# A change to a kernel

A Trainium2 kernel in Tile. Each change is traced through the code before it is run; then its result is given, and at the end why.

## The inputs

From the reference program:

~~~python
D_MODEL = 1024
BATCH = 1
SEQ = 512
DEPTH = 2
DEC_BATCH = 1
DEC_SEQ = 32
PAST_LEN = 1024
CHUNK = 64
N_A_LAYERS = DEPTH // 2
N_B_LAYERS = DEPTH - N_A_LAYERS
PLE_DIM = 256
D_FF = 2816
NORM_EPS = 1e-6
SSM_EXPAND = 2
D_INNER = SSM_EXPAND * D_MODEL
SSM_HEAD_DIM = 64
SSM_HEADS = D_INNER // SSM_HEAD_DIM
SSM_GROUPS = 4
SSM_HEADS_PER_GROUP = SSM_HEADS // SSM_GROUPS
D_STATE = 128
CONV_W = 4
CONV_DIM = D_INNER + 2 * SSM_GROUPS * D_STATE
IN_DIM = D_INNER + CONV_DIM + SSM_HEADS
SSD_CHUNK = CHUNK
SB_HEAD_DIM = 64
SB_HEADS = D_MODEL // SB_HEAD_DIM
SB_KV_HEADS = 4
SB_Q_PER_KV = SB_HEADS // SB_KV_HEADS
Q_BLOCK = 128
kernel_name = "yoco_mamba2_stickbreak_stream_step"
~~~

The reference program's inputs, by name, type and shape:

~~~text
x_prompt: float32 [1, 512, 1024]
x_sample: float32 [1, 32, 1024]
p_prompt: float32 [2, 1, 512, 256]
p_sample: float32 [2, 1, 32, 256]
state_ssm: float32 [1, 1, 32, 64, 128]
state_conv: float32 [1, 1, 3, 3072]
cache_k: float32 [1, 1024, 4, 64]
cache_v: float32 [1, 1024, 4, 64]
ffn_norm: float32 [2, 2, 1024]
ffn_w_gate: float32 [2, 2, 1024, 2816]
ffn_w_up: float32 [2, 2, 1024, 2816]
ffn_w_down: float32 [2, 2, 2816, 1024]
mix_norm: float32 [2, 1024]
ssm_w_in: float32 [1, 1024, 5152]
ssm_conv_w: float32 [1, 4, 3072]
ssm_conv_b: float32 [1, 3072]
ssm_dt_bias: float32 [1, 32]
ssm_a_log: float32 [1, 32]
ssm_d: float32 [1, 32]
ssm_norm: float32 [1, 2048]
ssm_w_out: float32 [1, 2048, 1024]
kv_norm: float32 [1024]
w_k: float32 [1024, 256]
w_v: float32 [1024, 256]
sb_w_q: float32 [1, 1024, 1024]
sb_w_o: float32 [1, 1024, 1024]
ple_norm: float32 [2, 1024]
ple_w_gate: float32 [2, 1024, 1024]
ple_w_proj: float32 [2, 256, 1024]
final_norm: float32 [1024]
~~~

## The kernel

This version passes the check below. Parts that the changes do not touch are left out, as marked.

~~~python
import concourse.bass as bass
import concourse.tile as tile
from concourse import mybir
F32 = mybir.dt.float32
F32R = mybir.dt.float32r
BF16 = mybir.dt.bfloat16
AF = mybir.ActivationFunctionType
ALU = mybir.AluOpType
P = 128
D = 1024
KC = D // P
TP = 512
TS = 32
T = TP + TS
H = T // 2
FF = 2816
NF = FF // P
GROUPS = ((0, 8), (8, 16), (16, 22))
NG = 4
NCH = 4
W = 547
SOFF = 515
PAST = 1024
EPS = 1e-6
BIG = -1.0e30
SP = 5
NORMS = {"f00": 0, "f01": 1, "f10": 2, "f11": 3, "m0": 4, "m1": 5, "kv": 6, "p0": 7, "p1": 8, "fin": 9}
def _body(tc, io):
    nc = tc.nc
    V, S, G, TE = nc.vector, nc.scalar, nc.gpsimd, nc.tensor
    from contextlib import ExitStack
    with ExitStack() as ctx:
        const = ctx.enter_context(tc.tile_pool(name="const", bufs=1))
        pool = ctx.enter_context(tc.tile_pool(name="pool", bufs=1))
        def halves(ap):
            return ap.rearrange("p (a b) -> p a b", a=2)
        xg = {}
        def open_xg():
            xg["st"] = ExitStack()
            xg["pool"] = xg["st"].enter_context(tc.tile_pool(name="xg", bufs=1, side="right", reuse_waits="tile"))
        open_xg()
        ctx.callback(lambda: xg["st"].close())
        gains = const.tile([P, 10, KC], F32, name="gains")
        nc.sync.dma_start(gains, io["gains"])
        x = [pool.tile([P, T], F32, tag=f"x{c}", name=f"x{c}") for c in range(KC)]
        vecs = const.tile([P, 24 * 4 + 24 + 16 + 16 + 2], F32, name="vecs")
# ... lines 47 to 53 left out
        hist = const.tile([P, 24, 3], F32, name="hist")
        nc.scalar.dma_start(hist, io["hist"])
        ones = const.tile([P, P], F32, name="ones")
        V.memset(ones, 1.0)
        epsb = const.tile([P, 1], F32, name="epsb")
        V.memset(epsb, EPS)
        ident = const.tile([P, P], F32, name="ident")
        G.affine_select(out=ident, in_=ones, compare_op=ALU.is_equal, fill=0.0, base=0, pattern=[[-1, P]], channel_multiplier=1)
        upper = const.tile([P, P], F32, name="upper")
        G.affine_select(out=upper, in_=ones, compare_op=ALU.is_ge, fill=0.0, base=0, pattern=[[1, P]], channel_multiplier=-1)
        identb = const.tile([P, P], BF16, name="identb")
        V.tensor_copy(identb, ident)
        def fetch_w(ap, n):
            raw = pool.tile([P, 1024], F32, tag="wraw", name="wraw", bufs=2)
            nc.sync.dma_start(raw[:, :n], ap)
            return raw
        def load_w(ap, n, eng=None, raw=None):
            if raw is None:
                raw = fetch_w(ap, n)
            hi = pool.tile([P, 1024], F32R, tag="whi", name="whi", bufs=2)
            S.activation(hi[:, :n], raw[:, :n], AF.Copy)
            lo = pool.tile([P, 1024], F32R, tag="wlo", name="wlo", bufs=2)
            (eng or V).tensor_tensor(out=lo[:, :n], in0=raw[:, :n], in1=hi[:, :n].bitcast(F32), op=ALU.subtract)
            return hi, lo
        def product(ps, wgt, xs, first=True, last=True, off=0):
            hi, lo = wgt
            n = len(xs)
            for k, (xh, xl) in enumerate(xs):
                wh = hi[:, off + k * P:off + (k + 1) * P]
                wl = lo[:, off + k * P:off + (k + 1) * P]
                steps = ((wh, xh), (wh, xl), (wl, xh))
                for j, (w, v) in enumerate(steps):
                    for a in range(2):
                        TE.matmul(ps[:, a, :H], w, v[:, a * H:(a + 1) * H],
                                  start=first and k == 0 and j == 0, stop=last and k == n - 1 and j == 2)
        def split(dst_hi, dst_lo, src):
            S.activation(dst_hi, src, AF.Copy)
            V.tensor_tensor(out=dst_lo, in0=src, in1=dst_hi.bitcast(F32), op=ALU.subtract)
# ... lines 92 to 96 left out
        class Norm:
            def __init__(self, name, ring=None, share=None):
                self.g = NORMS[name]
                self.name = name
                self.ring = ring
                self.share = share
                self.parts = [None] * KC
                self.acc = None
            def chunk(self, c):
                if self.ring is None:
                    h = xg["pool"].tile([P, T], F32R, tag=f"xh{c}", name=f"xh{c}")
                    l = xg["pool"].tile([P, T], F32R, tag=f"xl{c}", name=f"xl{c}")
                else:
                    h, l = self.ring()
                if self.share is None:
                    tag = "sq" if self.acc is not None else "acc"
                    sq = pool.tile([P, T], F32, tag=tag, name=tag, bufs=2 if tag == "sq" else 1)
# ... lines 114 to 121 left out
                self.parts[c] = (h, l)
            def scale(self, psum):
                if self.share is not None:
                    self.r = self.share.r
                else:
                    self.r = rsqrt_of(psum, [self.acc], D)
                return self.r
        def rsqrt_of(psum, accs, n, tag="r"):
# ... lines 130 to 133 left out
            y = pool.tile([P, T], F32, tag="sq", name="ry", bufs=2)
            S.activation(halves(y[:, :]), ps[:, :, :H], AF.Abs_reciprocal_sqrt, bias=epsb, scale=1.0 / n)
            m = pool.tile([P, T], F32, tag="sq", name="rm", bufs=2)
# ... lines 137 to 139 left out
            r = pool.tile([P, T], F32, tag=tag, name=tag)
            V.scalar_tensor_tensor(out=r, in0=m, scalar=1.5, in1=y, op0=ALU.add, op1=ALU.mult)
            return r
        def ffn(i, norm, after, psum, tmp, ring):
            r = None
            for lo_f, hi_f in GROUPS:
                hs = []
                for f in range(lo_f, hi_f):
# ... lines 148 to 156 left out
                    t = tmp.tile([P, T], F32, tag="ft", name="ft", bufs=2)
                    V.tensor_tensor(out=halves(t[:, :]), in0=pg[:, :, :H], in1=rv, op=ALU.mult)
                    S.activation(t, t, AF.Silu)
                    u = tmp.tile([P, T], F32, tag="fu", name="fu", bufs=2)
# ... lines 161 to 174 left out
        def ple_inputs(i, tmp):
            pr = tmp.tile([P, 2, T], F32, tag="plr", name="plr", bufs=1)
            nc.scalar.dma_start(pr, io["p"][i])
            ph = tmp.tile([P, 2, T], F32R, tag="plh", name="plh", bufs=1)
            pl = tmp.tile([P, 2, T], F32R, tag="pll", name="pll", bufs=1)
            split(ph, pl, pr)
            return [(ph[:, k, :], pl[:, k, :]) for k in range(2)]
        def ple(i, norm, after, psum, tmp):
            ps_in = ple_inputs(i, tmp)
            prj = tmp.tile([P, KC, T], F32, tag="plp", name="plp")
# ... lines 185 to 191 left out
            for m in range(KC):
# ... lines 193 to 197 left out
                t = tmp.tile([P, T], F32, tag="ft", name="ft", bufs=2)
# ... lines 199 to 203 left out
        def mamba(norm, after):
            with tc.tile_pool(name="mt", bufs=1, reuse_waits="tile") as tmp, \
                    tc.tile_pool(name="mp", bufs=2, space=bass.MemoryType.PSUM, reuse_waits="tile") as pm, \
                    tc.tile_pool(name="ma", bufs=4, space=bass.MemoryType.PSUM, reuse_waits="tile") as pa, \
                    tc.tile_pool(name="md", bufs=1, space=bass.MemoryType.DRAM) as pd:
                def psum():
                    return pm.tile([P, 2, 512], F32, tag="mm", name="mm")
                def aux():
                    return pa.tile([P, 512], F32, tag="aux", name="aux")
# ... lines 213 to 217 left out
                def hm(name, tag, bufs):
                    return tmp.tile([32, T], F32, tag=tag, name=name, bufs=bufs)
                acoef = const.tile([32, 1], F32, name="acoef")
# ... lines 221 to 254 left out
                acs_d = pd.tile([32, T], F32, name="acs_d")
                nc.scalar.dma_start(acs_d, acs)
                tok = tmp.tile([P, 5, 96], F32, tag="tok", name="tok")
# ... lines 258 to 262 left out
                cstate = tmp.tile([P, 24, 6], F32, tag="cstate", name="cstate")
                def conv_tile(j, unit, dst):
# ... lines 265 to 267 left out
                    u = tmp.tile([P, 550], F32, tag="cu", name="cu", bufs=2)
# ... lines 269 to 275 left out
                    cv = tmp.tile([P, W], F32, tag="cv", name="cv", bufs=2)
# ... lines 277 to 281 left out
                def in_proj(g):
                    o = {}
                    o["B"] = tmp.tile([P, W], F32, tag="B", name="B", bufs=2)
                    conv_tile(16 + g, 32 + g, o["B"])
                    o["C"] = tmp.tile([P, W], F32, tag="C", name="C", bufs=2)
                    conv_tile(20 + g, 36 + g, o["C"])
                    o["x"] = tmp.tile([P, 4, W], F32, tag="xs", name="xs", bufs=2)
                    for t in range(4):
                        conv_tile(4 * g + t, 16 + 4 * g + t, o["x"][:, t, :])
                    return o
                def in_proj_z(g):
                    z = tmp.tile([P, 4, T], F32, tag="z", name="z", bufs=1)
                    for t in range(4):
                        wgt = load_w(io["win"][4 * g + t], 1024)
                        ps = psum()
                        product(ps, wgt, norm.parts)
                        zt = tmp.tile([P, T], F32, tag="cv", name="zt", bufs=2)
                        V.tensor_tensor(out=halves(zt[:, :]), in0=ps[:, :, :H], in1=rv, op=ALU.mult)
                        S.activation(z[:, t, :], zt, AF.Silu)
                    return z
                def ssd(g, o):
                    y = tmp.tile([P, 4, T], F32, tag="y", name="y", bufs=1)
                    state = None
                    for c, (off, n) in enumerate(chunks):
# ... lines 306 to 308 left out
                        ab = tmp.tile([P, 8, n], F32, tag="ab", name="ab", bufs=2)
# ... lines 310 to 312 left out
                        cb = tmp.tile([P, P], F32, tag="cb", name="cb", bufs=1)
                        V.tensor_tensor(out=cb[:n, :n], in0=pc[:n, :n], in1=upper[:n, :n], op=ALU.mult)
                        ex = tmp.tile([P, 8, n], F32, tag="ex", name="ex", bufs=2)
# ... lines 316 to 322 left out
                        xd = tmp.tile([P, 8, 64], F32, tag="xd", name="xd", bufs=2)
                        V.tensor_tensor(out=xd[:n], in0=px[:n, :].rearrange("p (h d) -> p h d", d=64),
                                        in1=tok[:n, c, 32 + 8 * g:40 + 8 * g].unsqueeze(2).to_broadcast([n, 8, 64]), op=ALU.mult)
                        xw = tmp.tile([P, 8, 64], F32, tag="xw", name="xw", bufs=2)
# ... lines 327 to 330 left out
                        btok = tmp.tile([P, P], F32, tag="btok", name="btok", bufs=1)
                        V.tensor_copy(btok[:n, :], pb[:n, :P])
                        if sample:
                            state = tmp.tile([P, 8, 64], F32, tag="st", name="st", bufs=3)
                            nc.scalar.dma_start(state, io["ssm"][:, g * 512:(g + 1) * 512])
                        S.activation(ab, ab, AF.Exp)
                        fade = tmp.tile([P, 8, 1], F32, tag="fade", name="fade", bufs=2)
# ... lines 338 to 356 left out
                        new = tmp.tile([P, 8, 64], F32, tag="st", name="st", bufs=3)
# ... lines 358 to 369 left out
                def gnorm(g, y, z):
                    accs = []
                    for t in range(4):
                        (V if t % 2 else G).tensor_tensor(out=y[:, t, :], in0=y[:, t, :], in1=z[:, t, :], op=ALU.mult)
                        tag = "sq" if accs else "acc"
                        sq = pool.tile([P, T], F32, tag=tag, name=tag, bufs=2 if tag == "sq" else 1)
# ... lines 376 to 382 left out
                    for t in range(4):
                        V.scalar_tensor_tensor(out=y[:, t, :], in0=y[:, t, :], scalar=ssmg[:, 4 * g + t:4 * g + t + 1], in1=rg,
                                               op0=ALU.mult, op1=ALU.mult)
                        h = tmp.tile([P, T], F32R, tag="yh", name="yh", bufs=4)
                        l = tmp.tile([P, T], F32R, tag="yl", name="yl", bufs=4)
                        split(h, l, y[:, t, :])
                        parts.append((h, l))
                    return parts
                def out_proj(g, parts):
                    for m in range(KC):
                        if m % 2 == 0:
                            wgt = load_w(io["wout"][g, m // 2], 1024)
                        ps = psum()
                        product(ps, wgt, parts, off=(m % 2) * 512)
                        V.tensor_tensor(out=halves(x[m][:, :]), in0=ps[:, :, :H], in1=halves(x[m][:, :]), op=ALU.add)
                        if g == NG - 1:
                            after(m)
                cur = in_proj(0)
                waiting = None
                for g in range(NG):
                    y = ssd(g, cur)
                    if g + 1 < NG:
                        cur = in_proj(g + 1)
                    if waiting is not None:
                        out_proj(g - 1, waiting)
                    waiting = gnorm(g, y, in_proj_z(g))
                out_proj(NG - 1, waiting)
                nc.scalar.dma_start(io["conv"], cstate)
        def keys(norm, psum, tmp, kvp):
            kT, vT, vtok, kk, kl = [], [], [], [], []
            r = None
            for a in range(2):
                for which, lst in ((0, kT), (1, vT)):
# ... lines 416 to 420 left out
                    t = (tmp if which else kvp).tile([P, T], F32, tag=f"kv{which}{a}", name=f"kv{which}{a}")
# ... lines 422 to 424 left out
            for a in range(2):
                both = []
                low = kvp.tile([P, TP], F32R, name=f"kl{a}")
                for b in range(2):
                    own, other = slice(64 * b, 64 * b + 64), slice(64 - 64 * b, 128 - 64 * b)
                    t = kvp.tile([P, TP], F32R, name=f"kk{a}{b}")
                    S.activation(t[own, :], kT[a][own, :TP], AF.Copy)
                    V.tensor_tensor(out=low[own, :], in0=kT[a][own, :TP], in1=t[own, :].bitcast(F32), op=ALU.subtract)
                    S.activation(t[other, :], kT[a][own, :TP], AF.Copy)
                    both.append(t)
                kk.append(both)
                kl.append(low)
            for blk in range(5):
                n = P if blk < 4 else TS
                ps = psum()
                for a in range(2):
                    TE.transpose(ps[:n, 0, a * P:(a + 1) * P], vT[a][:, blk * P:blk * P + n], ident)
                t = kvp.tile([P, 256], F32, name=f"vt{blk}")
                V.tensor_copy(t[:n, :], ps[:n, 0, :256])
                vtok.append(t)
            return kT, kk, kl, vtok
        def attention(norm, after, kT, kk, kl, vtok):
            with ExitStack() as keep, \
                    tc.tile_pool(name="ap", bufs=1, space=bass.MemoryType.PSUM, reuse_waits="tile") as pp:
                qp = keep.enter_context(tc.tile_pool(name="aq", bufs=1, reuse_waits="tile"))
                def psum(tag="mm"):
                    return pp.tile([P, 2, 512], F32, tag=tag, name=tag, bufs=2 if tag == "z" else 1)
                qT = [qp.tile([P, 4, T], F32, name=f"qT{a}") for a in range(2)]
                def queries(a):
                    for c in range(4 * a, 4 * a + 4):
                        wgt = load_w(io["wq"][c], 1024)
                        ps = psum("z" if c in (1, 2) else "mm")
                        product(ps, wgt, norm.parts)
                        if c == 0:
                            norm.scale(lambda: psum("z"))
                        V.scalar_tensor_tensor(out=halves(qT[a][:, c % 4, :]), in0=ps[:, :, :H], scalar=0.125,
                                               in1=halves(norm.r[:, :]), op0=ALU.mult, op1=ALU.mult)
                def mix(a, tmp, tags):
                    parts = []
                    for e in range(4):
                        h = tmp.tile([P, T], F32R, name=f"oh{a}{e}")
                        l = tmp.tile([P, T], F32R, name=f"ol{a}{e}")
                        for i in range(2):
                            cols = slice(i * H, (i + 1) * H)
                            split(h[:, cols], l[:, cols], qT[a][:, e, cols])
                        parts.append((h, l))
                    for m in range(KC):
                        wgt = load_w(io["wo"][m, :, 512 * a:512 * a + 512], 512)
                        ps = psum(tags[m % len(tags)])
                        product(ps, wgt, parts)
                        V.tensor_tensor(out=halves(x[m][:, :]), in0=ps[:, :, :H], in1=halves(x[m][:, :]), op=ALU.add)
                        if a == 1:
                            after(m)
                with tc.tile_pool(name="at", bufs=1, reuse_waits="tile") as tmp:
                    ntri = tmp.tile([P, P], F32R, name="ntri")
                    nones = tmp.tile([P, P], F32R, name="nones")
                    tri = tmp.tile([P, P], F32, name="tri")
# ... lines 482 to 484 left out
                    mask = tmp.tile([P, 4, P], BF16, name="mask")
                    G.memset(mask, 0.0)
                    G.affine_select(out=mask, in_=mask, compare_op=ALU.is_gt, fill=BIG, base=0, pattern=[[0, 4], [1, P]], channel_multiplier=-1)
                    masks = tmp.tile([TS, 8, TS], BF16, name="masks")
                    G.memset(masks, 0.0)
                    G.affine_select(out=masks, in_=masks, compare_op=ALU.is_gt, fill=BIG, base=0, pattern=[[0, 8], [1, TS]], channel_multiplier=-1)
                    mask = mask[:, :, :].rearrange("p a b -> p (a b)")
                    masks = masks[:, :, :].rearrange("p a b -> p (a b)")
                    def query_parts(a):
                        qq = []
                        for b in range(2):
                            own, other = slice(64 * b, 64 * b + 64), slice(64 - 64 * b, 128 - 64 * b)
                            t = tmp.tile([P, 4, TP], F32R, tag=f"qq{b}", name=f"qq{b}")
                            for e in range(4):
                                S.activation(t[own, e, :], qT[a][own, e, :TP], AF.Copy)
                                V.tensor_tensor(out=t[other, e, :], in0=qT[a][own, e, :TP], in1=t[own, e, :].bitcast(F32), op=ALU.subtract)
                            qq.append(t)
                        return qq
                    turn = [0]
                    def softplus(t, z):
                        turn[0] += 1
                        if turn[0] % 2:
                            S.activation(t, z, AF.Abs)
                            S.activation(t, t, AF.Exp, scale=-1.0)
                            S.activation(t, t, AF.Ln, bias=1.0)
                            V.scalar_tensor_tensor(out=t, in0=z, scalar=0.0, in1=t, op0=ALU.max, op1=ALU.add)
                        else:
                            V.tensor_scalar(t, z, 40.0, None, op0=ALU.min)
                            S.activation(t, t, AF.Exp)
                            S.activation(t, t, AF.Ln, bias=1.0)
                            V.tensor_tensor(out=t, in0=z, in1=t, op=ALU.max)
                    def parts_tile(width):
                        return (tmp.tile([P, 2, width], F32R, tag="sh", name="sh", bufs=SP),
                                tmp.tile([P, 2, width], F32R, tag="sl", name="sl", bufs=SP))
                    def halve(sh, sl, t):
                        G.tensor_scalar(sh, t, 1.0, 0.0, op0=ALU.mult, op1=ALU.add)
                        V.tensor_tensor(out=sl, in0=t, in1=sh.bitcast(F32), op=ALU.subtract)
                    def add(out, lhsT, rhs, start=False, stop=False):
                        TE.matmul(out, lhsT, rhs, start=start, stop=stop, skip_group_check=True)
                    def cum(out, n, b, later, sh, sl):
                        for n2, h2, l2 in later:
                            add(out, nones[:n2, :n], h2[:n2, b, :])
                            add(out, nones[:n2, :n], l2[:n2, b, :])
                        add(out, ntri[:n, :n], sh[:n, b, :])
                        add(out, ntri[:n, :n], sl[:n, b, :], stop=True)
                    def prompt(a, qb, qq):
                        later = []
                        po = pp.tile([P, 512], F32, tag="o", name="o", bufs=2)
                        cols = slice(qb * P, (qb + 1) * P)
                        for kb in range(qb, -1, -1):
                            keys = slice(kb * P, (kb + 1) * P)
                            ps = psum("z")
                            sh, sl = parts_tile(512)
                            at = tmp.tile([P, 2, 512], F32, tag="at", name="at", bufs=2)
                            for b in range(2):
                                rows = slice(64 * b, 64 * b + 64)
                                z = ps[:, b, :]
                                zq = z.rearrange("p (e q) -> p e q", e=4)
                                add(zq, kk[a][b][:, keys], qq[b][:, :, cols], start=True)
                                add(zq, kl[a][rows, keys], qq[b][rows, :, cols])
                                if kb == qb:
                                    add(z, identb, mask)
                                t = tmp.tile([P, 512], F32, tag="zt", name="zt", bufs=3)
                                softplus(t, z)
                                halve(sh[:, b, :], sl[:, b, :], t)
                            for b in range(2):
                                cum(ps[:, b, :], P, b, later, sh, sl)
                                S.activation(at[:, b, :], ps[:, b, :], AF.Exp)
                            later.append((P, sh, sl))
                            for b in range(2):
                                kv = 2 * a + b
                                add(po[64 * b:64 * b + 64, :], vtok[kb][:, kv * 64:kv * 64 + 64], at[:, b, :],
                                    start=kb == qb, stop=kb == 0)
                        V.tensor_copy(qT[a][:, :, cols], po[:, :].rearrange("p (e q) -> p e q", e=4))
                    def sample(ax):
                        later = []
                        po = pp.tile([P, 512], F32, tag="o", name="o", bufs=2)
                        run = ax.tile([P, 2, 256], F32, name="run")
                        G.memset(run, 0.0)
                        for kb in range(PAST // P, -1, -1):
                            new = kb == PAST // P
                            n = TS if new else P
                            if not new:
                                kc = ax.tile([P, 2, P], F32, tag="kc", name="kc", bufs=3)
                                nc.scalar.dma_start(kc, io["kc"][:, :, kb * P:(kb + 1) * P])
                                vc = ax.tile([P, 256], F32, tag="vc", name="vc", bufs=3)
                                nc.scalar.dma_start(vc, io["vc"][:, kb, :])
                            ps = psum("z")
                            for a in range(2):
                                for b in range(2):
                                    rows = slice(64 * b, 64 * b + 64)
                                    key = kT[a][rows, TP:T] if new else kc[rows, a, :]
                                    add(ps[:n, b, a * P:(a + 1) * P].rearrange("p (e q) -> p e q", e=4), key, qT[a][rows, :, TP:T], start=a == 0)
                            if new:
                                for b in range(2):
                                    add(ps[:n, b, :256], identb[:n, :n], masks)
                            z = ps[:n, :, :256]
                            t = tmp.tile([P, 2, 256], F32, tag="zt", name="zt", bufs=3)
                            softplus(t[:n], z)
                            sh, sl = parts_tile(256)
                            halve(sh[:n], sl[:n], t[:n])
                            for b in range(2):
                                cum(ps[:n, b, :256], n, b, later, sh, sl)
                            at = tmp.tile([P, 2, 256], F32, tag="at", name="at", bufs=2)
                            S.activation(at[:n], z, AF.Exp)
                            if kb > 0:
                                G.tensor_tensor(out=run[:n], in0=run[:n], in1=t[:n], op=ALU.add)
                                rh, rl = parts_tile(256)
                                halve(rh, rl, run)
                                later = [(P, rh, rl)]
                            for a in range(2):
                                for b in range(2):
                                    kv = 2 * a + b
                                    vv = vtok[4][:TS, kv * 64:kv * 64 + 64] if new else vc[:, kv * 64:kv * 64 + 64]
                                    add(po[64 * b:64 * b + 64, a * P:(a + 1) * P], vv, at[:n, b, a * P:(a + 1) * P],
                                        start=new and a == 0, stop=kb == 0)
                        for a in range(2):
                            V.tensor_copy(qT[a][:, :, TP:T], po[:, a * P:(a + 1) * P].rearrange("p (e q) -> p e q", e=4))
                    queries(0)
                    tc.keep_in_program_order(S.preload_act_table_set("natural_log_exp_and_others"))
                    qq = query_parts(0)
                    for qb in (3, 0, 2, 1):
                        prompt(0, qb, qq)
                    queries(1)
                    xg["st"].close()
                    with tc.tile_pool(name="ax", bufs=1, reuse_waits="tile") as ax:
                        sample(ax)
                        qq = query_parts(1)
                        for qb in (3, 0, 2, 1):
                            prompt(1, qb, qq)
                        mix(0, ax, ("mm",))
                open_xg()
                op = keep.enter_context(tc.tile_pool(name="ao", bufs=1, reuse_waits="tile"))
                mix(1, op, ("mm", "z", "z"))
        def phase():
            st = ExitStack()
            tmp = st.enter_context(tc.tile_pool(name="ff", bufs=1, reuse_waits="tile"))
            pp = st.enter_context(tc.tile_pool(name="fp", bufs=4, space=bass.MemoryType.PSUM, reuse_waits="tile"))
            def psum():
                return pp.tile([P, 2, 512], F32, tag="mm", name="mm")
            def ring():
                return (tmp.tile([P, T], F32R, tag="hh", name="hh", bufs=12),
                        tmp.tile([P, T], F32R, tag="hl", name="hl", bufs=12))
            return st, psum, tmp, ring
        n00 = Norm("f00")
        for c in range(KC):
            n00.chunk(c)
        st, psum, tmp, ring = phase()
        nm0 = Norm("m0")
        ffn(0, n00, nm0.chunk, psum, tmp, ring)
        st.close()
        n01 = Norm("f01")
        mamba(nm0, n01.chunk)
        kvp = ctx.enter_context(tc.tile_pool(name="kvp", bufs=1, reuse_waits="tile"))
        st, psum, tmp, ring = phase()
        np0 = Norm("p0", ring=ring)
        ffn(1, n01, np0.chunk, psum, tmp, ring)
# ... lines 642 to 652 left out
        st, psum, tmp, ring = phase()
# ... lines 654 to 656 left out
        def last(c):
            tag = "sq" if fin["acc"] is not None else "acc"
            sq = pool.tile([P, T], F32, tag=tag, name=tag, bufs=2 if tag == "sq" else 1)
            S.activation(sq, x[c], AF.Square)
            if fin["acc"] is None:
                fin["acc"] = sq
            else:
                V.tensor_tensor(out=fin["acc"], in0=fin["acc"], in1=sq, op=ALU.add)
        ple(1, np1, last, psum, tmp)
        r = rsqrt_of(psum, [fin["acc"]], D)
        for c in range(KC):
            o = tmp.tile([P, T], F32, tag="out", name="out", bufs=4)
# ... lines 669 to 671 left out
def kernel(**inputs):
# ... lines 673 to 675 left out
    g = {k: np.asarray(v) for k, v in inputs.items()}
    def units(w):
        k, m = w.shape
        return w.reshape(k // P, P, m // P, P).transpose(2, 1, 0, 3).reshape(m // P, P, k)
    def rows(v):
        v = v.reshape(v.shape[:-1] + (v.shape[-1] // P, P))
        return np.moveaxis(v, -1, 0)
# ... lines 683 to 707 left out
    wq = g["sb_w_q"][0].reshape(D, 2, 2, 4, 64).transpose(0, 1, 3, 2, 4).reshape(D, D)
    a["wq"] = units(wq)
    wo = g["sb_w_o"][0].reshape(2, 2, 4, 64, D).transpose(0, 2, 1, 3, 4).reshape(D, D)
# ... lines 711 to 717 left out
    arrays, io = {}, {}
    for name, v in a.items():
        v = np.ascontiguousarray(v)
        arrays["in_" + name] = v
        io[name] = nc.dram_tensor("in_" + name, v.shape, mybir.dt.from_np(v.dtype), kind="ExternalInput").ap()
    for name, shape in outs.items():
        io[name] = nc.dram_tensor("out_" + name, shape, F32, kind="ExternalOutput").ap()
# ... lines 725 to 728 left out
    def state(v):
        return np.ascontiguousarray(v.reshape(P, 32, 64).transpose(1, 2, 0))[None, None]
    conv = r["out_conv"].transpose(2, 1, 0).reshape(6, 3072)
    kv = r["out_kv_out"].transpose(0, 3, 1, 2).reshape(2, T, 4, 64)
# ... lines 733 to 736 left out
~~~

## The check

Each version is built for the chip and then run in the instruction-level simulator with its race detector on. The run must end, and the outputs must be finite and agree with the reference within bounds. A version can fail by a data race, a semaphore race, a deadlock, NaN or inf, wrong values, a read of memory that it has not written, or a refusal by the build. The simulator fills memory that was never written with NaN and refuses most reads of bytes that still belong to an earlier tile. Tile gives a tile its slot at its first write; tiles of one tag take their slots in the order in which the code first writes them, while other ready work may be reordered; a deadlock over slots is found when the kernel is built.

## Change 1, to the kernel above

~~~diff
--- before.py
+++ after.py
@@ -24,10 +24,40 @@
 EPS = 1e-6
 BIG = -1.0e30
 SP = 5
+ORDERED = "T"
 NORMS = {"f00": 0, "f01": 1, "f10": 2, "f11": 3, "m0": 4, "m1": 5, "kv": 6, "p0": 7, "p1": 8, "fin": 9}
+class Weave:
+    def __init__(self):
+        self.now, self.parts = 0.0, []
+    def add(self, gen):
+        self.parts.append([gen, 0.0])
+    def run(self):
+        while self.parts:
+            part = next((p for p in self.parts if p[1] <= self.now), None)
+            if part is None:
+                self.now = min(p[1] for p in self.parts)
+                continue
+            try:
+                cost, wait = next(part[0])
+                self.now += cost
+                part[1] = self.now + wait
+            except StopIteration:
+                self.parts.remove(part)
+POLL = (0.0, 0.25)
 def _body(tc, io):
     nc = tc.nc
-    V, S, G, TE = nc.vector, nc.scalar, nc.gpsimd, nc.tensor
+    ordered = set()
+    class Engine:
+        def __init__(self, name, engine):
+            self.name, self.engine = name, engine
+        def __getattr__(self, op):
+            def emit(*args, **kw):
+                ins = getattr(self.engine, op)(*args, **kw)
+                if self.name in ordered:
+                    tc.keep_in_program_order(ins)
+                return ins
+            return emit
+    V, S, G, TE = (Engine(n, e) for n, e in (("V", nc.vector), ("S", nc.scalar), ("G", nc.gpsimd), ("T", nc.tensor)))
     from contextlib import ExitStack
     with ExitStack() as ctx:
         const = ctx.enter_context(tc.tile_pool(name="const", bufs=1))
@@ -447,34 +477,29 @@
             with ExitStack() as keep, \
                     tc.tile_pool(name="ap", bufs=1, space=bass.MemoryType.PSUM, reuse_waits="tile") as pp:
                 qp = keep.enter_context(tc.tile_pool(name="aq", bufs=1, reuse_waits="tile"))
-                def psum(tag="mm"):
-                    return pp.tile([P, 2, 512], F32, tag=tag, name=tag, bufs=2 if tag == "z" else 1)
                 qT = [qp.tile([P, 4, T], F32, name=f"qT{a}") for a in range(2)]
-                def queries(a):
-                    for c in range(4 * a, 4 * a + 4):
-                        wgt = load_w(io["wq"][c], 1024)
-                        ps = psum("z" if c in (1, 2) else "mm")
-                        product(ps, wgt, norm.parts)
-                        if c == 0:
-                            norm.scale(lambda: psum("z"))
-                        V.scalar_tensor_tensor(out=halves(qT[a][:, c % 4, :]), in0=ps[:, :, :H], scalar=0.125,
-                                               in1=halves(norm.r[:, :]), op0=ALU.mult, op1=ALU.mult)
-                def mix(a, tmp, tags):
-                    parts = []
-                    for e in range(4):
-                        h = tmp.tile([P, T], F32R, name=f"oh{a}{e}")
-                        l = tmp.tile([P, T], F32R, name=f"ol{a}{e}")
-                        for i in range(2):
-                            cols = slice(i * H, (i + 1) * H)
-                            split(h[:, cols], l[:, cols], qT[a][:, e, cols])
-                        parts.append((h, l))
-                    for m in range(KC):
-                        wgt = load_w(io["wo"][m, :, 512 * a:512 * a + 512], 512)
-                        ps = psum(tags[m % len(tags)])
-                        product(ps, wgt, parts)
-                        V.tensor_tensor(out=halves(x[m][:, :]), in0=ps[:, :, :H], in1=halves(x[m][:, :]), op=ALU.add)
-                        if a == 1:
-                            after(m)
+                def logits():
+                    return pp.tile([P, 2, 512], F32, tag="z", name="z", bufs=3)
+                def bank(tag):
+                    return pp.tile([P, 512], F32, tag=tag, name=tag, bufs=1)
+                def query(c, a, ps, i):
+                    cols = slice(i * H, (i + 1) * H)
+                    V.scalar_tensor_tensor(out=qT[a][:, c % 4, cols], in0=ps, scalar=0.125, in1=norm.r[:, cols],
+                                           op0=ALU.mult, op1=ALU.mult)
+                def half_product(ps, wgt, parts, i):
+                    hi, lo = wgt
+                    for k, (xh, xl) in enumerate(parts):
+                        wh, wl = hi[:, k * P:(k + 1) * P], lo[:, k * P:(k + 1) * P]
+                        for j, (w, v) in enumerate(((wh, xh), (wh, xl), (wl, xh))):
+                            TE.matmul(ps[:, :H], w, v[:, i * H:(i + 1) * H], start=k == 0 and j == 0, stop=k == len(parts) - 1 and j == 2)
+                        yield 0.35, 0.0
+                def split_o(tmp, a, e):
+                    h = tmp.tile([P, T], F32R, name=f"oh{a}{e}")
+                    l = tmp.tile([P, T], F32R, name=f"ol{a}{e}")
+                    for i in range(2):
+                        cols = slice(i * H, (i + 1) * H)
+                        split(h[:, cols], l[:, cols], qT[a][:, e, cols])
+                    return h, l
                 with tc.tile_pool(name="at", bufs=1, reuse_waits="tile") as tmp:
                     ntri = tmp.tile([P, P], F32R, name="ntri")
                     nones = tmp.tile([P, P], F32R, name="nones")
@@ -527,95 +552,177 @@
                             add(out, nones[:n2, :n], l2[:n2, b, :])
                         add(out, ntri[:n, :n], sh[:n, b, :])
                         add(out, ntri[:n, :n], sl[:n, b, :], stop=True)
-                    def prompt(a, qb, qq):
-                        later = []
-                        po = pp.tile([P, 512], F32, tag="o", name="o", bufs=2)
-                        cols = slice(qb * P, (qb + 1) * P)
-                        for kb in range(qb, -1, -1):
-                            keys = slice(kb * P, (kb + 1) * P)
-                            ps = psum("z")
-                            sh, sl = parts_tile(512)
-                            at = tmp.tile([P, 2, 512], F32, tag="at", name="at", bufs=2)
+                    now = {"units": 0, "parts": 0, "o": True, "done": set()}
+                    def unit(a, qb, kb, st):
+                        while now["units"] == 3 or now["parts"] == SP or f"q{a}" not in now["done"]:
+                            yield POLL
+                        now["units"] += 1
+                        now["parts"] += 1
+                        cols, keys = slice(qb * P, (qb + 1) * P), slice(kb * P, (kb + 1) * P)
+                        ps = logits()
+                        sh, sl = parts_tile(512)
+                        for b in range(2):
+                            rows = slice(64 * b, 64 * b + 64)
+                            zq = ps[:, b, :].rearrange("p (e q) -> p e q", e=4)
+                            add(zq, kk[a][b][:, keys], qq[a][b][:, :, cols], start=True)
+                            add(zq, kl[a][rows, keys], qq[a][b][rows, :, cols])
+                            if kb == qb:
+                                add(ps[:, b, :], identb, mask)
+                        for b in range(2):
+                            t = tmp.tile([P, 512], F32, tag="zt", name="zt", bufs=4)
+                            softplus(t, ps[:, b, :])
+                            halve(sh[:, b, :], sl[:, b, :], t)
+                        st["later"].append((P, sh, sl))
+                        if kb == 0:
+                            now["done"].add(f"z{a}{qb}")
+                        yield 1.3 if kb == qb else 0.86, 6.5
+                        at = tmp.tile([P, 2, 512], F32, tag="at", name="at", bufs=2)
+                        for b in range(2):
+                            cum(ps[:, b, :], P, b, st["later"][:qb - kb], sh, sl)
+                            S.activation(at[:, b, :], ps[:, b, :], AF.Exp)
+                        now["units"] -= 1
+                        if kb == 0:
+                            now["parts"] -= qb + 1
+                        yield 0.86 * (1 + qb - kb), 1.3
+                        while st["next"] != kb or (kb == qb and not now["o"]):
+                            yield POLL
+                        if kb == qb:
+                            now["o"] = False
+                            st["o"] = bank("o")
+                        for b in range(2):
+                            kv = 2 * a + b
+                            add(st["o"][64 * b:64 * b + 64, :], vtok[kb][:, kv * 64:kv * 64 + 64], at[:, b, :], start=kb == qb, stop=kb == 0)
+                        st["next"] -= 1
+                        if kb == 0:
+                            V.tensor_copy(qT[a][:, :, cols], st["o"][:, :].rearrange("p (e q) -> p e q", e=4))
+                            now["o"] = True
+                            now["done"].add(f"o{a}{qb}")
+                        yield 0.86, 0.0
+                    def sample_unit(kb, st):
+                        while now["units"] == 3 or now["parts"] >= SP - 1 or "ax" not in now:
+                            yield POLL
+                        ax = now["ax"]
+                        now["units"] += 1
+                        now["parts"] += 2
+                        new = kb == PAST // P
+                        n = TS if new else P
+                        if not new:
+                            kc = ax.tile([P, 2, P], F32, tag="kc", name="kc", bufs=3)
+                            nc.sync.dma_start(kc, io["kc"][:, :, kb * P:(kb + 1) * P])
+                            vc = ax.tile([P, 256], F32, tag="vc", name="vc", bufs=3)
+                            nc.sync.dma_start(vc, io["vc"][:, kb, :])
+                        ps = logits()
+                        for a in range(2):
                             for b in range(2):
                                 rows = slice(64 * b, 64 * b + 64)
-                                z = ps[:, b, :]
-                                zq = z.rearrange("p (e q) -> p e q", e=4)
-                                add(zq, kk[a][b][:, keys], qq[b][:, :, cols], start=True)
-                                add(zq, kl[a][rows, keys], qq[b][rows, :, cols])
-                                if kb == qb:
-                                    add(z, identb, mask)
-                                t = tmp.tile([P, 512], F32, tag="zt", name="zt", bufs=3)
-                                softplus(t, z)
-                                halve(sh[:, b, :], sl[:, b, :], t)
+                                key = kT[a][rows, TP:T] if new else kc[rows, a, :]
+                                add(ps[:n, b, a * P:(a + 1) * P].rearrange("p (e q) -> p e q", e=4), key, qT[a][rows, :, TP:T], start=a == 0)
+                        if new:
                             for b in range(2):
-                                cum(ps[:, b, :], P, b, later, sh, sl)
-                                S.activation(at[:, b, :], ps[:, b, :], AF.Exp)
-                            later.append((P, sh, sl))
+                                add(ps[:n, b, :256], identb[:n, :n], masks)
+                        z = ps[:n, :, :256]
+                        t = tmp.tile([P, 2, 256], F32, tag="zt", name="zt", bufs=4)
+                        softplus(t[:n], z)
+                        sh, sl = parts_tile(256)
+                        halve(sh[:n], sl[:n], t[:n])
+                        later = st["later"]
+                        if new:
+                            st["run"] = ax.tile([P, 2, 256], F32, name="run")
+                            G.memset(st["run"], 0.0)
+                        if kb > 0:
+                            run = st["run"]
+                            G.tensor_tensor(out=run[:n], in0=run[:n], in1=t[:n], op=ALU.add)
+                            rh, rl = parts_tile(256)
+                            halve(rh, rl, run)
+                            st["later"] = [(P, rh, rl)]
+                        yield 0.9, 5.5
+                        for b in range(2):
+                            cum(ps[:n, b, :256], n, b, later, sh, sl)
+                        at = tmp.tile([P, 2, 256], F32, tag="at", name="at", bufs=2)
+                        S.activation(at[:n], z, AF.Exp)
+                        now["units"] -= 1
+                        now["parts"] -= 1 if new else 3 if kb == 0 else 2
+                        yield 0.9, 1.0
+                        while st["next"] != kb or (new and not now["o"]):
+                            yield POLL
+                        if new:
+                            now["o"] = False
+                            st["o"] = bank("o")
+                        po = st["o"]
+                        for a in range(2):
                             for b in range(2):
                                 kv = 2 * a + b
-                                add(po[64 * b:64 * b + 64, :], vtok[kb][:, kv * 64:kv * 64 + 64], at[:, b, :],
-                                    start=kb == qb, stop=kb == 0)
-                        V.tensor_copy(qT[a][:, :, cols], po[:, :].rearrange("p (e q) -> p e q", e=4))
-                    def sample(ax):
-                        later = []
-                        po = pp.tile([P, 512], F32, tag="o", name="o", bufs=2)
-                        run = ax.tile([P, 2, 256], F32, name="run")
-                        G.memset(run, 0.0)
-                        for kb in range(PAST // P, -1, -1):
-                            new = kb == PAST // P
-                            n = TS if new else P
-                            if not new:
-                                kc = ax.tile([P, 2, P], F32, tag="kc", name="kc", bufs=3)
-                                nc.scalar.dma_start(kc, io["kc"][:, :, kb * P:(kb + 1) * P])
-                                vc = ax.tile([P, 256], F32, tag="vc", name="vc", bufs=3)
-                                nc.scalar.dma_start(vc, io["vc"][:, kb, :])
-                            ps = psum("z")
+                                vv = vtok[4][:TS, kv * 64:kv * 64 + 64] if new else vc[:, kv * 64:kv * 64 + 64]
+                                add(po[64 * b:64 * b + 64, a * P:(a + 1) * P], vv, at[:n, b, a * P:(a + 1) * P], start=new and a == 0, stop=kb == 0)
+                        st["next"] -= 1
+                        if kb == 0:
                             for a in range(2):
-                                for b in range(2):
-                                    rows = slice(64 * b, 64 * b + 64)
-                                    key = kT[a][rows, TP:T] if new else kc[rows, a, :]
-                                    add(ps[:n, b, a * P:(a + 1) * P].rearrange("p (e q) -> p e q", e=4), key, qT[a][rows, :, TP:T], start=a == 0)
-                            if new:
-                                for b in range(2):
-                                    add(ps[:n, b, :256], identb[:n, :n], masks)
-                            z = ps[:n, :, :256]
-                            t = tmp.tile([P, 2, 256], F32, tag="zt", name="zt", bufs=3)
-                            softplus(t[:n], z)
-                            sh, sl = parts_tile(256)
-                            halve(sh[:n], sl[:n], t[:n])
-                            for b in range(2):
-                                cum(ps[:n, b, :256], n, b, later, sh, sl)
-                            at = tmp.tile([P, 2, 256], F32, tag="at", name="at", bufs=2)
-                            S.activation(at[:n], z, AF.Exp)
-                            if kb > 0:
-                                G.tensor_tensor(out=run[:n], in0=run[:n], in1=t[:n], op=ALU.add)
-                                rh, rl = parts_tile(256)
-                                halve(rh, rl, run)
-                                later = [(P, rh, rl)]
-                            for a in range(2):
-                                for b in range(2):
-                                    kv = 2 * a + b
-                                    vv = vtok[4][:TS, kv * 64:kv * 64 + 64] if new else vc[:, kv * 64:kv * 64 + 64]
-                                    add(po[64 * b:64 * b + 64, a * P:(a + 1) * P], vv, at[:n, b, a * P:(a + 1) * P],
-                                        start=new and a == 0, stop=kb == 0)
+                                V.tensor_copy(qT[a][:, :, TP:T], po[:, a * P:(a + 1) * P].rearrange("p (e q) -> p e q", e=4))
+                            now["o"] = True
+                            now["done"].add("s")
+                        yield 0.43, 0.0
+                    def later_queries():
+                        for c in range(4, KC):
+                            wgt = load_w(io["wq"][c], 1024)
+                            for i in range(2):
+                                ps = bank("f")
+                                yield from half_product(ps, wgt, norm.parts, i)
+                                query(c, 1, ps[:, :H], i)
+                        xg["st"].close()
+                        now["ax"] = keep2.enter_context(tc.tile_pool(name="ax", bufs=1, reuse_waits="tile"))
+                        while not all(f"z0{qb}" in now["done"] for qb in range(4)):
+                            yield POLL
+                        qq.append(query_parts(1))
+                        yield 0.0, 6.0
+                        now["done"].add("q1")
+                    def first_mix():
+                        while "s" not in now["done"] or not all(f"o0{qb}" in now["done"] for qb in range(4)):
+                            yield POLL
+                        parts = [split_o(now["ax"], 0, e) for e in range(4)]
+                        yield 0.0, 3.0
+                        for m in range(KC):
+                            wgt = load_w(io["wo"][m, :, :512], 512)
+                            for i in range(2):
+                                ps = bank("f")
+                                yield from half_product(ps, wgt, parts, i)
+                                cols = slice(i * H, (i + 1) * H)
+                                V.tensor_tensor(out=x[m][:, cols], in0=ps[:, :H], in1=x[m][:, cols], op=ALU.add)
+                    for c in range(4):
+                        wgt = load_w(io["wq"][c], 1024)
+                        ps = logits()
+                        product(ps, wgt, norm.parts)
+                        if c == 0:
+                            norm.scale(logits)
+                        for i in range(2):
+                            query(c, 0, ps[:, i, :H], i)
+                    tc.keep_in_program_order(S.preload_act_table_set("natural_log_exp_and_others"))
+                    qq = [query_parts(0)]
+                    now["done"].add("q0")
+                    ordered.update(ORDERED)
+                    with ExitStack() as keep2:
+                        weave = Weave()
                         for a in range(2):
-                            V.tensor_copy(qT[a][:, :, TP:T], po[:, a * P:(a + 1) * P].rearrange("p (e q) -> p e q", e=4))
-                    queries(0)
-                    tc.keep_in_program_order(S.preload_act_table_set("natural_log_exp_and_others"))
-                    qq = query_parts(0)
-                    for qb in (3, 0, 2, 1):
-                        prompt(0, qb, qq)
-                    queries(1)
-                    xg["st"].close()
-                    with tc.tile_pool(name="ax", bufs=1, reuse_waits="tile") as ax:
-                        sample(ax)
-                        qq = query_parts(1)
-                        for qb in (3, 0, 2, 1):
-                            prompt(1, qb, qq)
-                        mix(0, ax, ("mm",))
+                            for qb in (3, 0, 2, 1):
+                                st = {"later": [], "next": qb}
+                                for kb in range(qb, -1, -1):
+                                    weave.add(unit(a, qb, kb, st))
+                            if a == 0:
+                                st = {"later": [], "next": PAST // P}
+                                for kb in range(PAST // P, -1, -1):
+                                    weave.add(sample_unit(kb, st))
+                        weave.add(later_queries())
+                        weave.add(first_mix())
+                        weave.run()
+                    ordered.clear()
                 open_xg()
                 op = keep.enter_context(tc.tile_pool(name="ao", bufs=1, reuse_waits="tile"))
-                mix(1, op, ("mm", "z", "z"))
+                parts = [split_o(op, 1, e) for e in range(4)]
+                for m in range(KC):
+                    wgt = load_w(io["wo"][m, :, 512:], 512)
+                    ps = logits()
+                    product(ps, wgt, parts)
+                    V.tensor_tensor(out=halves(x[m][:, :]), in0=ps[:, :, :H], in1=halves(x[m][:, :]), op=ALU.add)
+                    after(m)
         def phase():
             st = ExitStack()
             tmp = st.enter_context(tc.tile_pool(name="ff", bufs=1, reuse_waits="tile"))
~~~

### Trace

1. The hunks in order.
   - Constants: `ORDERED = "T"`, the class `Weave`, and `POLL`. The wrapper `Engine` pins TensorE instructions while `ordered` holds "T".
   - `attention`: `psum` with tags "mm" and "z" gives way to `logits()` (tag "z", 2 banks, bufs=3) and `bank(tag)` (1 bank, tags "o" and "f", bufs=1). `query`, `half_product` and `split_o` are new.
   - `prompt` and `sample` become generators `unit` and `sample_unit`. Tag "zt" goes from 3 to 4 slots, "at" stays at 2, "sh"/"sl" stay at 5, and the cache loads move to `nc.sync`.
   - `later_queries` and `first_mix` are woven in. The last mix becomes straight code on `logits()`.

2. PSUM space. "z" takes 3 x 2 = 6 banks, "o" 1 and "f" 1, so 8 of 8. A half product writes 272 fp32 columns, below 512, inside one bank, with `start` only at k=0, j=0. In "o", b=0 and b=1 start on partitions 0 and 64, different quadrants. In the sample, a=0 starts the group and a=1 finds its bits clear and overwrites at disjoint columns, as the Trainium skill's PSUM page allows. This fits.

3. Operands. `x[m][:, cols]` with `ps[:, :H]` has one PSUM input on VectorE, as does `query`. GpSimd's `halve` reads `t` or `run`, both SBUF. `run` is fully zeroed by `G.memset` before the 32-partition add, so halving all 128 partitions reads no unwritten bytes. The `zt` growth is one slot of 2 KiB; the whole total cannot be formed from the printed lines.

4. Does `Weave` keep list order among pollers? A poll sets ready time now+0.25. Every yield that follows a decrement of `units` or `parts` costs at least 0.86, so all pollers are ready again and the first in the list is served. Each chain's stages therefore come in descending kb, and `later[:qb - kb]` holds exactly the earlier entries. For kb=0, qb=3 it takes three entries, all appended. The order is sound.

5. Do counters `units` and `parts` match slots? `units` caps "z" at 3 live. Over the sample, `parts` adds 9 x 2 = 18 and subtracts 1 + 7 x 2 + 3 = 18. Prompt chains give back qb+1. Both balance. No counter covers tag "at", whose two slots are written in stage 2 and read only in stage 3, after `while st["next"] != kb or (... not now["o"])`.

6. Can three "at" tiles be live in a way that cannot resolve? First trips, a=0, by clock:
   - Stage 1 of (3,3), (3,2), (3,1) ends at 1.3, 2.16, 3.02. `later_queries` fills until 7.92.
   - (3,3) stage 2 ends at 8.78, (3,2) stage 2 at 10.50, (3,3) stage 3 at 11.36. (3,1) stage 2 ends at 13.94, (3,2) stage 3 at 14.80.
   - (3,0) starts, (3,1) stage 3 ends at 16.52, (0,0) starts. Stage 2 of (3,0) ends at 25.81 and of (0,0) at 26.67: two "at" tiles. Stage 3 of (3,0) follows at 27.97, of (0,0) at 28.83.
   
   No third tile is asked for here without an earlier stage 3 being emitted.

7. Middle trips, a=0. (2,2), (2,1), (2,0) hold at most two "at" tiles, and (2,1) stage 3 comes at 41.88, before (1,1) stage 2 at 44.46. (1,0) stage 3 ends near 54.36. `later_queries` has 4 x 2 x 8 = 64 yields and ends near 58.56. It opens `ax`, emits `query_parts(1)` and will add "q1" at 64.56. Up to here the tag holds.

8. The sample meets the a=1 units next.
   - Near 58.8, sample kb=8 starts: units 1, parts 2. kb=7 starts: units 2, parts 4. kb=6 stops at `now["parts"] >= SP - 1`.
   - After "q1", near 64.6, unit (a=1, 3,3) tests `units == 3` (2) and `parts == SP` (4), and starts: units 3, parts 5.
   - Sample kb=8 stage 2 leaves parts 4; kb=7 stage 2 leaves parts 2, units 1. kb=6 starts: parts 4, units 2.
   - Sample kb=8 stage 3 sets `now["o"] = False` near 68.6. It becomes True only in sample kb=0's stage 3.
   - Unit (a=1, 3,2) starts: units 3, parts 5, ready near 76.8.

9. Continuing: near 72.4, (a=1, 3,3) runs stage 2 and writes an "at" tile. Its stage 3 polls, because the sample holds "o". Near 74.1, sample kb=6 runs stage 2 and takes the other slot. Then kb=5 starts (parts 3 to 5), and kb=6 stage 3 frees its tile near 76. Near 76.8, (a=1, 3,2) runs stage 2 and takes that slot. Its stage 3 waits for `st["next"]`, hence for (3,3), hence for "o". Both "at" slots now belong to tiles whose readers come after the whole sample.

10. Near 81.4, sample kb=5 runs `S.activation(at[:n], z, AF.Exp)` into a third "at" tile. The cycle:
   - that write needs a slot, so a stage 3 of (3,3) or (3,2) at a=1;
   - (3,3) stage 3 writes a new `bank("o")`, with bufs=1, so it needs the sample's "o" released by the copies in sample kb=0;
   - those copies read what sample kb=5's stage 3 matmuls add into "o", and these read the missing "at" tile.
   
   TensorE is also pinned to this order. Could another scheduler order help? First writes of tag "at" follow code order: (3,3) and (3,2) precede kb=5. ScalarE reordering across them is not available, and the data dependencies close the cycle regardless. The old code finished `sample(ax)` before the a=1 prompts, so no such holding arose.

11. Is the timeline fragile? Only (3,3) and (3,2) of a=1 must pass stage 2 before the sample's last stage 2. Their ready times are about 72.4 and 76.8, with kb=5 at 81.4 and kb=4 to 0 still unstarted. Small arithmetic errors cannot change this. The costs are Python constants, so the order is fixed at build.

12. Remaining places. `first_mix` waits for "s" and all "o0" and uses "f" alone, after `later_queries` is done with it. `ax` is set before `first_mix` reads it. The cache tiles `kc` and `vc` have 3 slots each, and at most two sample units are live near the cycle. The final mix on `logits()` runs after `keep2` closes and adds nothing. Several bodies (norm.chunk, rsqrt_of) are left out and do not bear on this.

13. Weighing: banks, operands and the counted tags close. The uncounted "at" tag, together with the single "o" bank, forms a slot cycle on every schedule, to be met while the kernel is built, before any value is computed. The forecast is a deadlock.

Verdict before the run: it deadlocks (chance of passing: 4 in 100).

### Result

The version deadlocked.

~~~text
DeadlockException: Deadlock detected!
Tile wraw_19857 (needed by I-19858, InstDMACopy from kernel.py::98) is waiting for a slot of tag 'wraw' (without tag= or offset=, a tile's tag is its name) of pool 'pool' (bufs=2); all of that tag's slots are held by wraw_19775, wraw_19820.
Tile whi_19777 (needed by I-19778, InstActivation from kernel.py::55) is waiting for a slot of tag 'whi' (without tag= or offset=, a tile's tag is its name) of pool 'pool' (bufs=2); all of that tag's slots are held by whi_19614, whi_19648.
Tile vc_19293 (needed by I-19294, InstDMACopy from kernel.py::613) is waiting for a slot of tag 'vc' (without tag= or offset=, a tile's tag is its name) of pool 'ax' (bufs=3); all of that tag's slots are held by vc_19171, vc_19219, vc_19256.
Tile at_19215 (needed by I-19216, InstActivation from kernel.py::55) is waiting for a slot of tag 'at' (without tag= or offset=, a tile's tag is its name) of pool 'at' (bufs=2); all of that tag's slots are held by at_19152, at_19196.
Tile kc_19365 (needed by I-19366, InstDMACopy from kernel.py::611) is waiting for a slot of tag 'kc' (without tag= or offset=, a tile's tag is its name) of pool 'ax' (bufs=3); all of that tag's slots are held by kc_19254, kc_19291, kc_19328.
If the tiles on a line above must be live at the same time, raise bufs= for their tag or give some of them another tag.
  line 832, in kernel: with tile.TileContext(nc) as tc:
~~~

## Trying a fix

Steps 9 and 10 found this: at_19215, sample kb=5's weights, waits while at_19152 and at_19196 hold the (3,3) and (3,2) units at a=1. The vc, kc, whi and wraw lines follow from it. Units at a=1 must start after the sample releases "o"; more slots only delay the cycle.

~~~diff
--- before.py
+++ after.py
@@ -555,5 +555,5 @@
                     now = {"units": 0, "parts": 0, "o": True, "done": set()}
                     def unit(a, qb, kb, st):
-                        while now["units"] == 3 or now["parts"] == SP or f"q{a}" not in now["done"]:
+                        while now["units"] == 3 or now["parts"] == SP or f"q{a}" not in now["done"] or (a == 1 and "s" not in now["done"]):
                             yield POLL
                         now["units"] += 1
~~~

"s" is added only after the sample's last "o" matmuls and copies are emitted, so no a=1 tile can hold "at" across them. Prompt units then write "at" in the order in which they take "o". The sample needs nothing from those units, so the polling ends. `first_mix` still overlaps them. Remaining risk: the total of SBUF with four "zt" slots, or a race or wrong value that the deadlock hid. A pass is likelier than not. Chance of passing: 77 in 100.

The patched version passed the check.

The pass confirms that the a=1 prompts no longer close the cycle and that no further fault was hidden from the check; it was not run on a chip. The patch cures the fault but over-orders: stage 1 of those units now waits for "s" too, so their overlap with the sample is given up, while that with `first_mix` stays. "more slots only delay the cycle" is false: ten a=1 units make a finite need, so enough slots would end it, space permitting. "must start after" is too strong: by the printed counters, holding back only stage 2, where "at" is written, until "s" would also break the cycle, though that was not run.

## Why change 1 failed

The rule is the stated Tile one: tiles of one tag get their slots in code order, and a slot stays taken until its last reader is done. So units that wait for the single "o" bank must not hold every "at" slot while the chain that holds the bank still has "at" tiles to write. That cannot happen where both are taken in one order. Before the change `sample(ax)` stood whole before the a=1 prompts, which kept the two orders alike; the woven units lost that.

On a chip. The build stops while the instructions are being ordered, so no program exists and nothing reaches a chip.

The trace in hindsight. Step 5 found the uncounted "at" tag; steps 8 to 10 decided the case, and the message and the passing run agree with them. The parts sum of 18 against 18 in step 5 also holds. Step 10's clause "the data dependencies close the cycle regardless" is false: the sample needs no data from the a=1 units, and only the "at" slots that they hold, by the order of first writes, close it. Step 4's list order holds within a chain, not between chains: sample kb=6 and kb=5 stand earlier in the list, yet (3,3) of a=1 starts before both and (3,2) before kb=5, because the sample's test `now["parts"] >= SP - 1` is the stricter one. Step 3 left the SBUF total open; the patched version built and passed, so it fits. The full "kc" and "vc" slots do not refute step 12, since they fill behind the stalled sample. The trace named no second fault.

To carry over. When straight code becomes interleaved generators, list every slot-limited tag held across a yield and check that a counter, an order or enough slots cover it. Above all, check where the stage that frees it waits for a slot held by another chain.
